# A change to a kernel

A Trainium2 kernel in Tile. Each change is traced through the code before it is run; then its result is given, and at the end why.

## The inputs

From the reference program:

~~~python
D_MODEL = 1024
BATCH = 1
SEQ = 1024
DEPTH = 2
DEC_BATCH = 1
DEC_SEQ = 64
PAST_LEN = 128
CHUNK = 64
N_A = DEPTH // 2
N_B = DEPTH - N_A
RMS_EPS = 1e-5
RW_HEAD = 64
RW_HEADS = D_MODEL // RW_HEAD
D_DECAY_LORA = 64
D_AAA_LORA = 64
D_GATE_LORA = 160
LNX_EPS = 64e-5
HEAD_DIM = 64
N_Q_HEADS = D_MODEL // HEAD_DIM
N_KV_HEADS = 4
GROUP = N_Q_HEADS // N_KV_HEADS
WINDOW = 128
WIN_CHUNKS = WINDOW // CHUNK
ROT_DIM = HEAD_DIM // 4
ROPE_THETA = 500000.0
ATTN_SCALE = 1.0 / math.sqrt(HEAD_DIM)
NEG_INF = -1e30
D_FF = ((8 * D_MODEL // 3 + 255) // 256) * 256
kernel_name = "yoco_rwkv7_swa_sink_stream_step"
_drawn_inputs = setup_inputs
def setup_inputs(seed: int = 0) -> dict:
    key = jax.random.key(seed)
    ks = iter(jax.random.split(key, 48))
    nrm = lambda shape, scale: jax.random.normal(next(ks), shape, jnp.float32) * scale
    gain = lambda shape: 1.0 + nrm(shape, 0.02)
    D = D_MODEL
    KVW = N_KV_HEADS * HEAD_DIM
    QW = N_Q_HEADS * HEAD_DIM
    return {
        "x_prompt": nrm((BATCH, SEQ, D), 1.0),
        "x_sample": nrm((DEC_BATCH, DEC_SEQ, D), 1.0),
        "state_wkv": nrm((N_A, DEC_BATCH, RW_HEADS, RW_HEAD, RW_HEAD), 0.5),
        "state_shift": nrm((N_A, DEC_BATCH, D), 1.0),
        "cache_k": nrm((DEC_BATCH, WINDOW, N_KV_HEADS, HEAD_DIM), 1.0),
        "cache_v": nrm((DEC_BATCH, WINDOW, N_KV_HEADS, HEAD_DIM), 1.0),
        "norm_mix": gain((DEPTH, D)),
        "norm_ffn": gain((DEPTH, D)),
        "rw_mu": jax.random.uniform(next(ks), (N_A, 6, D), jnp.float32),
        "rw_w_rkv": nrm((N_A, 3, D, D), D ** -0.5),
        "rw_w0": -1.5 + nrm((N_A, D), 1.0),
        "rw_w1": nrm((N_A, D, D_DECAY_LORA), D ** -0.5),
        "rw_w2": nrm((N_A, D_DECAY_LORA, D), 0.1 * D_DECAY_LORA ** -0.5),
        "rw_a0": nrm((N_A, D), 0.1),
        "rw_a1": nrm((N_A, D, D_AAA_LORA), D ** -0.5),
        "rw_a2": nrm((N_A, D_AAA_LORA, D), 0.5 * D_AAA_LORA ** -0.5),
        "rw_g1": nrm((N_A, D, D_GATE_LORA), D ** -0.5),
        "rw_g2": nrm((N_A, D_GATE_LORA, D), D_GATE_LORA ** -0.5),
        "rw_k_k": 0.85 + nrm((N_A, D), 0.02),
        "rw_k_a": gain((N_A, D)),
        "rw_r_k": nrm((N_A, RW_HEADS, RW_HEAD), 0.1),
        "rw_lnx_w": gain((N_A, D)),
        "rw_lnx_b": nrm((N_A, D), 0.02),
        "rw_w_o": nrm((N_A, D, D), D ** -0.5),
        "kv_norm": gain((D,)),
        "w_kv": nrm((D, 2 * KVW), D ** -0.5),
        "b_kv": nrm((2 * KVW,), 0.02),
        "w_q": nrm((N_B, D, QW), D ** -0.5),
        "b_q": nrm((N_B, QW), 0.02),
        "attn_sinks": nrm((N_B, N_KV_HEADS, GROUP), 1.0),
        "w_o": nrm((N_B, QW, D), QW ** -0.5),
        "b_o": nrm((N_B, D), 0.02),
        "ffn_w_in": nrm((DEPTH, D, 2 * D_FF), D ** -0.5),
        "ffn_w_out": nrm((DEPTH, D_FF, D), D_FF ** -0.5),
        "norm_final": gain((D,)),
    }
def setup_inputs(seed=0):
    import zlib
    import numpy as np
    out = dict(_drawn_inputs(seed))
    spreads = {}
    factors = {'norm_ffn': 2.966,
     'rw_w1': 6.173,
     'rw_w2': 5.738,
     'rw_k_k': 30.844,
     'rw_lnx_w': 4.653,
     'rw_lnx_b': 4.156,
     'kv_norm': 8.184,
     'b_kv': 8.128,
     'b_q': 8.0,
     'attn_sinks': 64.0,
     'b_o': 16.154,
     'norm_final': 23.221}
    for name, (base, spread) in spreads.items():
        noise = np.random.default_rng([zlib.crc32(name.encode()), seed]).standard_normal(out[name].shape)
        drawn = base * np.exp(spread * noise) if base else spread * noise
        out[name] = __import__('jax').numpy.asarray(drawn.astype(out[name].dtype))
    for name, factor in factors.items():
        out[name] = (out[name] * factor).astype(out[name].dtype)
    return out
~~~

## The kernel

This version passes the check below. Parts that the changes do not touch are left out, as marked.

~~~python
import math
from collections import deque, namedtuple
from contextlib import ExitStack
import concourse.bass as bass
import concourse.tile as tile
from concourse import mybir
from concourse._compat import with_exitstack
F32 = mybir.dt.float32
F32R = mybir.dt.float32r
AF = mybir.ActivationFunctionType
ALU = mybir.AluOpType
AX = mybir.AxisListType
PSUM = bass.MemoryType.PSUM
DRAM = bass.MemoryType.DRAM
EM05 = math.exp(-0.5)
LNX_EPS = 64e-5
def bc(ap, n):
    return ap.unsqueeze(len(ap.shape)).broadcast_to(list(ap.shape) + [n])
def mid(ap, n):
    return ap.unsqueeze(1).broadcast_to([ap.shape[0], n] + list(ap.shape[1:]))
class Two:
    def __init__(self, tc):
        self.tc, self.pe = tc, 0
    def at(self, pe, rest):
        self.pe, self.tc.cur_priority = int(pe * 1000000), int(rest * 1000000)
    def __enter__(self):
        self.rest, self.tc.cur_priority = self.tc.cur_priority, self.pe
    def __exit__(self, *a):
        self.pe, self.tc.cur_priority = self.tc.cur_priority, self.rest
        return False
class Rwkv:
    def __init__(self, tc, sb, ps, cst, scr):
        self.tc, self.nc, self.sb, self.ps, self.c, self.scr = tc, tc.nc, sb, ps, cst, scr
        self.n = 0
        self.two = Two(tc)
    def t(self, shape, tag, bufs=1, dt=F32):
        self.n += 1
        return self.sb.tile(shape, dt, name=f"r_{tag}_{self.n}", tag=tag, bufs=bufs)
    def p(self, shape, tag, bufs):
        self.n += 1
        return self.ps.tile(shape, F32, name=f"p_{tag}_{self.n}", tag=tag, bufs=bufs)
    def pp(self):
        return self.p([128, 512], "rp", 2)
    def pc(self):
        return self.p([128, 512], "rc", 2)
    def mm(self, *a, **k):
        with self.two:
            self.nc.tensor.matmul(*a, **k)
    def tr(self, *a):
        with self.two:
            self.nc.tensor.transpose(*a)
    def tmp(self, n=64):
        return self.t([128, 8, 65], "rt", 3)[:, :, :n]
    def start(self):
        nc = self.nc
        self.W = self.sb.tile([128, 8, 64], F32, name="W", tag="W", bufs=1)
        nc.gpsimd.memset(self.W, 0.0)
    def prep(self, ch):
        nc, c = self.nc, self.c
        V, S, G = nc.vector, nc.scalar, nc.gpsimd
        r = self.t([128, 8, 64], "r_r")
        k = self.t([128, 8, 64], "r_k")
        a = self.t([128, 8, 64], "r_a")
        s = self.t([128, 8, 64], "r_s", 2)
        flat = lambda x: x.rearrange("p a b -> p (a b)")
        for x, n in ((s, "s"), (k, "k"), (a, "a"), (r, "r")):
            nc.sync.dma_start(flat(x), self.scr[n][ch])
        kkr, sq = self.tmp(), self.tmp()
        G.tensor_tensor(out=kkr, in0=k, in1=bc(c["k_k"], 64), op=ALU.mult)
        S.activation(sq, kkr, AF.Square)
        pn = self.pp()[0:64, 0:16].rearrange("p (par j) -> p par j", par=2)
        for j in range(8):
            self.mm(pn[:, :, j], lhsT=sq[:, j, :], rhs=c["bd"][:, 0:128:64], start=True, stop=True)
        n4 = self.t([128, 32], "n4")
        for q in range(4):
# ... lines 76 to 78 left out
        V.reciprocal(out=n4, in_=n4)
        nl = self.t([128, 32], "nl", 3)
        V.transpose(out=nl, in_=n4)
        IP, P = s, self.tmp(65)
# ... lines 83 to 85 left out
        S.activation(IP, s, AF.Exp, scale=-1.0)
        PC = self.t([128, 8], "PC", 3)
        V.tensor_copy(PC, P[:, :, 63])
        AR = self.t([128, 8, 2, 64], "AR", 3)
        BK = self.t([128, 8, 2, 64], "BK")
        V.tensor_tensor(out=AR[:, :, 1, :], in0=r, in1=P, op=ALU.mult)
        kp = self.t([128, 8, 64], "rkr")
        V.scalar_tensor_tensor(out=kp, in0=a, scalar=-1.0, in1=bc(c["k_a"], 64), op0=ALU.add, op1=ALU.mult)
        V.scalar_tensor_tensor(out=kp, in0=kp, scalar=1.0, in1=k, op0=ALU.add, op1=ALU.mult)
        V.tensor_tensor(out=BK[:, :, 1, :], in0=kp, in1=IP, op=ALU.mult)
        V.tensor_tensor(out=a, in0=a, in1=kkr, op=ALU.mult)
        V.tensor_tensor(out=BK[:, :, 0, :], in0=a, in1=IP, op=ALU.mult)
        V.scalar_tensor_tensor(out=AR[:, :, 0, :], in0=kkr, scalar=-1.0, in1=Pex, op0=ALU.mult, op1=ALU.mult)
        G.tensor_tensor(out=kp, in0=kp, in1=r, op=ALU.mult)
        G.tensor_tensor(out=kp, in0=kp, in1=bc(c["r_k"], 64), op=ALU.mult)
        X = self.t([128, 16, 128], "G", 2)
        flat2 = lambda x: x.rearrange("p a b -> p (a b)")
        for g in range(2):
            ps = [self.pp().rearrange("p (a b) -> p a b", a=4) for _ in range(2)]
            for i in range(4):
                for par in range(2):
                    h = slice(64 * par, 64 * par + 64)
                    self.mm(ps[par][:, i, :], lhsT=flat2(BK[h, 4 * g + i]), rhs=flat2(AR[h, 4 * g + i]), start=True, stop=True)
            for par in range(2):
                V.tensor_tensor(out=X[:, 8 * par + 4 * g:8 * par + 4 * g + 4, :], in0=ps[par], in1=mid(c["mask"], 4), op=ALU.mult)
        vf = self.t([128, 8, 64], "vf", 3)
        nc.sync.dma_start(flat(vf), self.scr["v"][ch])
        pb = self.pp()
        self.mm(pb, lhsT=c["bd"], rhs=flat(kp), start=True, stop=True)
        V.tensor_tensor(out=flat(vf), in0=pb, in1=flat(vf), op=ALU.mult)
        return dict(AR=AR, BK=BK, X=X, PC=PC, vf=vf, nl=nl)
    def prep2(self, d):
        nc = self.nc
        V, S = nc.vector, nc.scalar
        AR, X = d["AR"], d["X"]
        d["W"] = self.inverse(X, d["nl"])
        Xh = X.rearrange("p (par j) t -> p j par t", par=2)
        V.tensor_copy(Xh[0:64, :, 0, 0:64], AR[0:64, :, 0, :])
        S.copy(Xh[0:64, :, 1, 0:64], AR[64:128, :, 0, :])
        flat2 = lambda x: x.rearrange("p a b -> p (a b)")
        BT = d["BT"] = self.t([128, 16, 64], "BT")
        ps = [self.pp().rearrange("p (a b) -> p a b", a=8) for _ in range(2)]
        for i in range(8):
            for par in range(2):
                h = slice(64 * par, 64 * par + 64)
                self.tr(ps[par][:, i, :], flat2(d["BK"][h, i]), self.c["id"][h, h])
        for par in range(2):
            S.copy(BT[:, 8 * par:8 * par + 8, :], ps[par])
    def inverse(self, X, nl):
        nc, c = self.nc, self.c
        V, S, G = nc.vector, nc.scalar, nc.gpsimd
        W = self.W
        Xh = X.rearrange("p (par j) t -> p j par t", par=2)
        st = self.t([128, 1024], "f4", 2)
        for q in range(4):
            d = 32 * (q % 2)
            src = Xh[d:d + 32, :, q // 2, d:d + 32].rearrange("p j t -> p t j").unsqueeze(2).broadcast_to([32, 32, 4, 8])
            S.copy(st[32 * q:32 * q + 32].rearrange("p (t g j) -> p t g j", g=4, j=8), src)
        N12 = self.t([128, 8, 32], "in12")
        S.copy(N12[0:32], Xh[0:32, :, 0, 32:64])
        S.copy(N12[64:96], Xh[0:32, :, 1, 32:64])
        NL = self.t([128, 1024], "f4", 2)
        V.transpose(out=NL, in_=st)
        NL = NL.rearrange("p (a b) -> p a b", a=32)
        V.tensor_tensor(out=NL, in0=NL, in1=mid(nl, 32), op=ALU.mult)
        one = NL.rearrange("p a b -> p (a b)")[:, 32:1024:66]
        ev = NL.rearrange("p (a two) b -> p a two b", two=2)
        Z = self.t([128, 1024], "f4", 2).rearrange("p (h c r b) -> p h c r b", h=2, c=4, r=4)
        tm = Z.rearrange("p h c r b -> p (h c r b)")[:, 0:512].rearrange("p (a b) -> p a b", b=32)
        V.tensor_tensor(out=tm, in0=bc(one, 32), in1=ev[:, :, 0, :], op=ALU.mult)
        V.tensor_tensor(out=ev[:, :, 1, :], in0=ev[:, :, 1, :], in1=tm, op=ALU.add)
# ... lines 157 to 170 left out
        XL = Z[:, :, 0]
        q4 = lambda x: x.rearrange("p h r (q f) -> p h (r q) f", f=4)[:, :, :, 0:2]
        V.tensor_copy(q4(XL), q4(Z[:, :, 3]))
        xe = XL.rearrange("p h r (a two) -> p h r a two", two=2)
        tm = Z[:, :, 1, :, 0:16]
        V.tensor_tensor(out=tm, in0=xe[:, :, :, :, 1], in1=one.unsqueeze(1).unsqueeze(1).broadcast_to([128, 2, 4, 16]), op=ALU.mult)
        V.tensor_tensor(out=xe[:, :, :, :, 0], in0=xe[:, :, :, :, 0], in1=tm, op=ALU.add)
        D3 = self.t([128, 3, 8, 32], "ixd")
        XD, WD, QT = D3[:, 0], D3[:, 1], D3[:, 2]
        for h in range(2):
            XO = Z[:, h, 1].rearrange("p a b -> p (a b)")
            V.transpose(out=XO, in_=XL[:, h].rearrange("p a b -> p (a b)"))
        for h in range(2):
            XO = Z[:, h, 1].rearrange("p a b -> p (a b)").rearrange("p (r g j) -> p j r g", r=4, g=4)
            V.tensor_copy(WD.rearrange("p j (r h g) -> p h j r g", r=4, h=2)[:, h], XO)
        V.transpose(out=XD.rearrange("p a b -> p (a b)"), in_=WD.rearrange("p a b -> p (a b)"))
# ... lines 187 to 190 left out
        ps = self.pc()[:, 0:256].rearrange("p (a b) -> p a b", a=8)
        for j in range(8):
            for lo in (0, 64):
                self.mm(ps[lo + 32:lo + 64, j, :], lhsT=N12[lo:lo + 32, j, :], rhs=XD[lo:lo + 32, j, :],
                                 start=True, stop=True)
        S.copy(QT[32:64], ps[32:64])
        V.tensor_copy(QT[96:128], ps[96:128])
        ps = self.pc()[:, 0:256].rearrange("p (a b) -> p a b", a=8)
        for j in range(8):
            for lo in (32, 96):
                self.mm(ps[lo - 32:lo, j, :], lhsT=QT[lo:lo + 32, j, :], rhs=WD[lo:lo + 32, j, :],
                                 start=True, stop=True)
        S.copy(W[0:32, :, 32:64], ps[0:32])
        V.tensor_copy(W[64:96, :, 32:64], ps[64:96])
        return W
    def chain(self, ch, d, M):
        nc = self.nc
        V, S, G = nc.vector, nc.scalar, nc.gpsimd
        sv = self.t([128, 16, 64], "sv")
        nc.sync.dma_start(sv[64:128].rearrange("p a b -> p (a b)"), self.scr["vt"][ch * 64:ch * 64 + 64, :])
        svh = sv.rearrange("p (j par) v -> p j par v", par=2)
        V.tensor_copy(svh[0:64, :, 0, :], M[0:64])
        S.copy(svh[0:64, :, 1, :], M[64:128])
        E = lambda x: x.rearrange("p (a b) -> p a b", a=8)
        Y, U0p = E(self.p([128, 512], "ry", 1)), E(self.pc())
        X, BT, W = d["X"], d["BT"], d["W"]
        heads = [(i, i // 2, slice(64 * (i % 2), 64 * (i % 2) + 64)) for i in range(16)]
        for i, j, h in heads:
            self.mm(U0p[h, j, :], lhsT=X[:, 8 * (i % 2) + j, 0:64], rhs=sv[:, i, :], start=True, stop=True)
        for i, j, h in heads:
            self.mm(Y[h, j, :], lhsT=d["AR"][h, j, 1, :], rhs=M[h, j, :], start=j == 0, stop=False)
        U0 = self.t([128, 8, 64], "yc")
        S.copy(U0, U0p)
        Up = E(self.pc())
        for i, j, h in heads:
            self.mm(Up[h, j, :], lhsT=W[h, j, :], rhs=U0[h, j, :], start=True, stop=True)
        V.tensor_copy(svh[0:64, :, 0, :], Up[0:64])
        S.copy(svh[0:64, :, 1, :], Up[64:128])
        Sp = E(self.pc())
        for i, j, h in heads:
            self.mm(Sp[h, j, :], lhsT=BT[:, 8 * (i % 2) + j, :], rhs=sv[:, i, :], start=True, stop=True)
        for i, j, h in heads:
            self.mm(Y[h, j, :], lhsT=X[:, 8 * (i % 2) + j, 64:128], rhs=sv[:, i, :], start=False, stop=j == 7)
        Mn = self.t([128, 8, 64], "M", 2)
        V.tensor_tensor(out=Mn, in0=Sp, in1=M, op=ALU.add)
        V.tensor_tensor(out=Mn, in0=Mn, in1=bc(d["PC"], 64), op=ALU.mult)
        return Mn, Y
    def post(self, ch, d, Y):
        nc, c = self.nc, self.c
        V, S, G = nc.vector, nc.scalar, nc.gpsimd
        flat = lambda x: x.rearrange("p a b -> p (a b)")
        vf, g = d["vf"], self.t([128, 8, 64], "g")
        nc.sync.dma_start(flat(g), self.scr["g"][ch])
        G.tensor_tensor(out=vf, in0=vf, in1=bc(c["lnx_b"], 64), op=ALU.add)
        G.tensor_tensor(out=vf, in0=vf, in1=g, op=ALU.mult)
        G.tensor_tensor(out=g, in0=g, in1=bc(c["lnx_w"], 64), op=ALU.mult)
        sm = self.t([128, 4, 8], "sm", 2)
        V.tensor_reduce(out=sm[:, 0, :], in_=Y, axis=AX.X, op=ALU.add)
        V.tensor_scalar(out=sm[:, 0, :], in0=sm[:, 0, :], scalar1=-1.0 / 64, scalar2=None, op0=ALU.mult)
        yc = self.t([128, 8, 64], "yc")
        V.tensor_tensor(out=yc, in0=Y, in1=bc(sm[:, 0, :], 64), op=ALU.add)
        S.activation(Y, yc, AF.Square)
        V.tensor_reduce(out=sm[:, 1, :], in_=Y, axis=AX.X, op=ALU.add)
        V.tensor_scalar(out=sm[:, 2, :], in0=sm[:, 1, :], scalar1=1.0 / 64, scalar2=LNX_EPS, op0=ALU.mult, op1=ALU.add)
        G.tensor_tensor(out=sm[:, 3, :], in0=sm[:, 2, :], in1=c["power"], op=ALU.pow)
        G.tensor_tensor(out=yc, in0=yc, in1=bc(sm[:, 3, :], 64), op=ALU.mult)
        for j in range(8):
            self.tr(Y[0:64, j, :], yc[0:64, j, :], c["id"][0:64, 0:64])
            self.mm(Y[64:128, j, :], lhsT=yc[64:128, j, :], rhs=c["id"][64:128, 64:128], start=True, stop=True)
        V.tensor_tensor(out=g, in0=Y, in1=g, op=ALU.mult)
        V.tensor_tensor(out=vf, in0=g, in1=vf, op=ALU.add)
        nc.sync.dma_start(self.scr["z"][ch], flat(vf))
LOW = (2.5, 4.5)
D, T_P, T_S, NCH = 1024, 1024, 64, 17
NF = 22
RMS_EPS = 1e-5
TA, TB, TBJ = 512, 576, 580
SOFF = 516
SCALE = 0.125
VEC = ("norm_mix0 norm_mix1 norm_ffn0 norm_ffn1 kv_norm norm_final mu0 mu1 mu2 mu3 mu4 mu5 "
       "a0 k_k k_a r_k lnx_w lnx_b b_q b_o shift b_kv sinks").split()
RING, EXTRA, EARLY = 11, 4, 13
Pair = namedtuple("Pair", "tag hi lo")
class Dense:
    def __init__(self, tc, sb, ps, c):
        self.tc, self.nc, self.sb, self.ps, self.c = tc, tc.nc, sb, ps, c
        self.n = self.turn = 0
        self.more = self.esb = None
        self.mixed = []
        self.spare, self.early = deque("x" * RING), deque()
    def t(self, shape, tag, bufs, dt=F32, sb=None):
        self.n += 1
        return (sb or self.sb).tile(shape, dt, name=f"{tag}_{self.n}", tag=tag, bufs=bufs)
    def st(self, w=584):
        return self.t([128, w], "st", 4)
    def tmp(self):
        return self.t([128, 580], "es", 4, sb=self.esb) if self.esb else self.st()
    def hx(self):
        return self.t([128, 584], "hx", 8)
    def bank(self):
        self.n += 1
        return self.ps.tile([128, 512], F32, name=f"dp_{self.n}", tag="dp", bufs=3)
    def raw(self):
        return self.t([128, 512], "wr", 3)
    def weight(self, src, rows=128, raw=None):
        return [self.piece(src[:, o:min(o + 512, src.shape[1])], rows, raw) for o in range(0, src.shape[1], 512)]
    def piece(self, src, rows=128, raw=None):
        nc = self.nc
        n = src.shape[1]
        hi, lo = self.t([128, 512], "wh", 6, F32R), self.t([128, 512], "wl", 6, F32R)
        self.turn += 1
        x, h, l = (raw or self.raw)()[:rows, :n], hi[:rows, :n], lo[:rows, :n]
        nc.sync.dma_start(x, src)
        nc.scalar.copy(h, x)
        (nc.gpsimd if self.turn % 3 == 0 else nc.vector).tensor_tensor(out=l, in0=x, in1=h, op=ALU.subtract)
        return h, l
    @staticmethod
    def part(w, o, n):
        h, l = w[o // 512]
        o %= 512
        return h[:, o:o + n], l[:, o:o + n]
    def pair(self, late=False):
        t = (self.early if self.early and not (late and self.spare) else self.spare).popleft()
        pool, bufs = {"x": (self.sb, RING), "m": (self.more, EXTRA), "e": (self.esb, EARLY)}[t]
        return Pair(t, *[self.t([128, 580], t + n, bufs, F32R, pool) for n in "hl"])
    def free(self, *pairs):
        for p in pairs:
            if p.tag != "e":
                self.spare.append(p.tag)
            elif self.esb:
                self.early.append(p.tag)
    def split(self, x, rows=128, eng=None, late=False):
        T = x.shape[1] if len(x.shape) == 2 else x.shape[1] * x.shape[2]
        p = self.pair(late)
        hi, lo = p.hi[:rows, :T], p.lo[:rows, :T]
        if len(x.shape) == 3:
            hi, lo = (y.rearrange("p (c t) -> p c t", t=64) for y in (hi, lo))
        self.nc.scalar.copy(hi, x)
        (eng or self.nc.vector).tensor_tensor(out=lo, in0=x, in1=hi, op=ALU.subtract)
        return p
    def mm(self, ps, parts):
        last = len(parts) - 1
        for i, (wh, wl, xh, xl) in enumerate(parts):
            self.nc.tensor.matmul(ps, lhsT=wh, rhs=xh, start=i == 0, stop=False)
            self.nc.tensor.matmul(ps, lhsT=wh, rhs=xl, start=False, stop=False)
            self.nc.tensor.matmul(ps, lhsT=wl, rhs=xh, start=False, stop=i == last)
    def full(self, src, xs, groups, evac):
        w = self.weight(src)
        for off, n in groups:
            ps = self.bank()[:, :n]
            self.mm(ps, [(*self.part(w, k * 128, 128), x.hi[:, off:off + n], x.lo[:, off:off + n]) for k, x in enumerate(xs)])
            evac(off, n, ps)
    def first(self, ws, xs, groups, evac):
        (off, n), = groups
        ps = [self.bank()[:, :n] for _ in ws]
        for k, x in enumerate(xs):
            for w, p in zip(ws, ps):
                (wh, wl), xh, xl = self.part(w, k * 128, 128), x.hi[:, off:off + n], x.lo[:, off:off + n]
                self.nc.tensor.matmul(p, lhsT=wh, rhs=xh, start=k == 0, stop=False)
                self.nc.tensor.matmul(p, lhsT=wl, rhs=xh, start=False, stop=False)
                self.nc.tensor.matmul(p, lhsT=wh, rhs=xl, start=False, stop=k == 7)
        for j, p in enumerate(ps):
            evac(j, off, n, p)
    def low(self, src, M, tag):
        nc, w = self.nc, self.t([128, 8, 2, M], tag, 1, F32R, self.esb)
        n = min(8, 512 // M)
        for k in range(0, 8, n):
            x, q = self.raw()[:, :n * M], slice(k, k + n)
            nc.sync.dma_start(x, src[:, k * M:k * M + n * M])
            x = x.rearrange("p (k m) -> p k m", m=M)
            nc.scalar.copy(w[:, q, 0, :], x)
            nc.vector.tensor_tensor(out=w[:, q, 1, :], in0=x, in1=w[:, q, 0, :], op=ALU.subtract)
        return w
    def low_banks(self, tag, groups):
        self.n += len(groups)
        return [self.ps.tile([128, 512], F32, name=f"lp_{self.n}_{i}", tag=tag, bufs=2) for i in range(len(groups))]
    def low_step(self, ps, w, k, x, groups):
        M = w.shape[3]
        wk = w[:, k].rearrange("p s m -> p (s m)")
        parts = [(0, 2 * M, x.hi), (0, M, x.lo)] if M <= 64 else [(0, M, x.hi), (M, 2 * M, x.hi), (0, M, x.lo)]
        if k == 7:
            parts.reverse()
        for (o, n), p in zip(groups, ps):
            for i, (a, b, y) in enumerate(parts):
                self.nc.tensor.matmul(p[:b - a, :n], lhsT=wk[:, a:b], rhs=y[:, o:o + n],
                                      start=k == 0 and i == 0, stop=k == 7 and i == len(parts) - 1)
    def low_sum(self, p, M, n):
        t = (self.t([128, 290], "ls", 2, sb=self.esb) if n <= 290 else self.tmp())[:M, :n]
        self.nc.scalar.copy(t, p[M:2 * M, :n])
        self.nc.vector.tensor_tensor(out=t, in0=p[:M, :n], in1=t, op=ALU.add)
        return t
    def behind(self, i, before):
        info = mybir.DependencyInfo(mybir.DependencyClass.Sync, mybir.DependencyReason.DATA)
        self.tc.add_manual_dep(i.ins, before.ins.name, info, reason="order")
    def stack(self, t, x, q):
        n = x.shape[0]
        self.nc.scalar.copy(t[:n, q], x)
        self.nc.vector.tensor_tensor(out=t[n:2 * n, q], in0=x, in1=t[:n, q], op=ALU.subtract)
class Norm:
    def __init__(self, dn, T, fast=False):
        self.dn, self.T, self.fast, self.k = dn, T, fast, 0
        self.blocks = [(b, o, min(128, T - o)) for b, o in enumerate(range(0, T, 128))]
    def add(self, x):
        dn, T, nc, k = self.dn, self.T, self.dn.nc, self.k
        self.k += 1
        if k == 0:
            self.acc = dn.t([128, 584], "lo", 2)
            nc.vector.tensor_tensor(out=self.acc[:, :T], in0=x, in1=x, op=ALU.mult)
            return
        sq = dn.tmp()
        nc.scalar.activation(sq[:, :T], x, AF.Square)
        e = nc.vector if self.fast or k in (2, 4, 6, 7) else nc.gpsimd
        e.tensor_tensor(out=self.acc[:, :T], in0=self.acc[:, :T], in1=sq[:, :T], op=ALU.add)
    def finish(self):
        dn, T, nc, c = self.dn, self.T, self.dn.nc, self.dn.c
        rn = dn.t([128, 8], "rn", 2)
        ps = dn.bank()
        for b, o, n in self.blocks:
            nc.tensor.matmul(ps[:n, b:b + 1], lhsT=self.acc[:, o:o + n], rhs=c["ones"][:, 0:1], start=True, stop=True)
        out = self.rs = dn.t([128, 584], "rstd", 1)
        full = T // 128
        for r, q in ((128, slice(0, full)), (T % 128, slice(full, full + 1))):
            if r and q.stop > q.start:
                nc.scalar.activation(rn[:r, q], ps[:r, q], AF.Sqrt, scale=1.0 / D, bias=c["eps_r"][:r])
                nc.vector.reciprocal(out=rn[:r, q], in_=rn[:r, q])
        dgs = dn.t([128, 584], "lo", 2)
        f, r = 128 * full, T % 128
        nc.vector.tensor_tensor(out=dgs[:, :f].rearrange("p (b q) -> p b q", q=128), in0=mid(c["id"], full), in1=bc(rn[:, 0:full], 128), op=ALU.mult)
        if r:
            nc.vector.tensor_scalar(out=dgs[:r, f:T], in0=c["id"][:r, :r], scalar1=rn[:r, full:full + 1], scalar2=None, op0=ALU.mult)
        yield
        for g, w, n in ((0, f, 128), (f, r, r)):
            if w:
                p = dn.bank()
                nc.tensor.matmul(p[:, :w], lhsT=c["ones"][:n, :], rhs=dgs[:n, g:g + w], start=True, stop=True)
                nc.scalar.copy(out[:, g:g + w], p[:, :w])
def go(job, *sides):
    for _ in job:
        for s in sides:
            next(s, None)
    for s in sides:
        for _ in s:
            pass
def several(n, gen):
    while True:
        for _ in range(n):
            if next(gen, gen) is gen:
                return
        yield
@with_exitstack
def tile_stream_step(ctx: ExitStack, tc: tile.TileContext, I, O):
    nc = tc.nc
    V, S, G = nc.vector, nc.scalar, nc.gpsimd
    cp = ctx.enter_context(tc.tile_pool(name="const", bufs=1))
    sb = ctx.enter_context(tc.tile_pool(name="dense", bufs=1))
    ps = ctx.enter_context(tc.tile_pool(name="psum", bufs=1, space=PSUM))
    dp = ctx.enter_context(tc.tile_pool(name="scratch", bufs=1, space=DRAM))
# ... lines 448 to 451 left out
    def load(half):
        hs = []
        for j in range(8):
            h = dn.hx()
            nc.sync.dma_start(h[:, 1:513], xin[half][:, j, :512])
            if half == "B":
                nc.sync.dma_start(h[:, SOFF + 1:SOFF + 65], xin[half][:, j, 512:576])
                G.memset(h[:, 513:SOFF + 1], 0.0)
            hs.append(h)
        return hs
    def const(n):
        c[n] = cp.tile(list(I[n].shape), F32, name="c_" + n, tag=n)
        nc.sync.dma_start(c[n], I[n])
    for n, w, x in (("eps_r", 1, RMS_EPS), ("power", 8, -0.5)):
        c[n] = cp.tile([128, w], F32, name=n, tag=n)
        G.memset(c[n], x)
    S.activation(cp.tile([128, 1], F32, name="warm", tag="warm"), c["eps_r"], AF.Sqrt)
    hA = load("A")
    const("id")
    vecs = cp.tile([128, 8 * len(VEC)], F32, name="vecs", tag="vecs")
    nc.sync.dma_start(vecs, I["vecs"])
    vec = {n: vecs[:, 8 * i:8 * i + 8] for i, n in enumerate(VEC)}
    c.update({n: vec[n] for n in ("k_k", "k_a", "r_k", "lnx_w", "lnx_b")})
    c["ones"] = cp.tile([128, 128], F32, name="ones", tag="ones")
    G.memset(c["ones"], 1.0)
    mu1 = cp.tile([128, 48], F32, name="mu1", tag="mu1")
    i0 = 8 * VEC.index("mu0")
    V.tensor_scalar(out=mu1, in0=vecs[:, i0:i0 + 48], scalar1=-1.0, scalar2=1.0, op0=ALU.mult, op1=ALU.add)
    scr = {n: dp.tile([NCH, 128, 512], F32, name="s_" + n, tag="s_" + n) for n in ("r", "k", "a", "g", "v", "z", "s")}
    scr["vt"] = dp.tile([NCH * 64, D], F32, name="s_vt", tag="s_vt")
    hlast = cp.tile([128, 8], F32, name="hlast", tag="hlast")
    shout = cp.tile([128, 2, 8], F32, name="shout", tag="shout")
    def put(name, half, j, stg):
        c0 = halves[half][2]
        dst = scr[name][c0:c0 + 8, :, j * 64:j * 64 + 64].rearrange("c p t -> p c t")
        nc.sync.dma_start(dst, stg[:, 0:512].rearrange("p (c t) -> p c t", t=64))
        if half == "B":
            nc.sync.dma_start(scr[name][16, :, j * 64:j * 64 + 64], stg[:, SOFF:SOFF + 64])
    def inputs(half, hs):
# ... lines 491 to 493 left out
        T = TA if half == "A" else TBJ
# ... lines 495 to 506 left out
        for j, h in enumerate(hs):
            if j in pool:
                G.tensor_tensor(out=h[:, 1:T + 1], in0=h[:, 1:T + 1], in1=rs[:, :T], op=ALU.mult)
            else:
                i = V.scalar_tensor_tensor(out=h[:, 1:T + 1], in0=h[:, 1:T + 1], scalar=vec["norm_mix0"][:, j:j + 1], in1=rs[:, :T],
                                           op0=ALU.mult, op1=ALU.mult)
                if half == "A" and j:
                    dn.behind(i, dn.mixed[j - 1])
            if half == "A":
# ... lines 516 to 526 left out
    def mix(hs, m, T, xs, late):
        for j, h in enumerate(hs):
            x = dn.tmp()[:, :T]
            S.activation(x, h[:, 1:T + 1], AF.Identity, scale=mu1[:, 8 * m + j:8 * m + j + 1])
            dn.mixed.append(V.scalar_tensor_tensor(out=x, in0=h[:, 0:T], scalar=vec[f"mu{m}"][:, j:j + 1], in1=x, op0=ALU.mult, op1=ALU.add))
            xs.append(dn.split(x, eng=G if j % (2 if T == TA else 4) else V, late=late))
            yield
    copy_out = {"A": V.tensor_copy, "B": S.copy}
    mixed = {"A": (TA, [(0, 512)]), "B": (TBJ, [(0, 290), (290, 290)])}
    def streamed(hs, half, name, step):
        for k, _ in enumerate(mixes(half, hs, name)):
            yield
            step(k, xs[half + name][k])
            dn.free(xs[half + name][k])
    def decay(half, hs):
        T, groups = mixed[half]
        c0 = halves[half][2]
        ps = dn.low_banks("rp", groups)
        yield from streamed(hs, half, "w", lambda k, x: dn.low_step(ps, low["w1"], k, x, groups))
        y = dn.pair(late=half == "B")
        for (o, n), p in zip(groups, ps):
            x, q = dn.low_sum(p, 64, n), slice(o, o + n)
            S.activation(x, x, AF.Tanh)
            dn.stack(y.hi, x, q)
# ... lines 551 to 553 left out
        def summed(hh, ch, n, sg):
            acc, out = dn.bank(), dn.st()
            for j in range(4):
                nc.tensor.matmul(acc[:, j * n:j * n + n], lhsT=sg[:n, j * 128:j * 128 + 128], rhs=c["tri"][:n, :n], start=True, stop=True)
            copy_out[half](out[:, :4 * n].rearrange("p (c j t) -> p c j t", j=4, t=64), acc[:, :4 * n].rearrange("p (j c t) -> p c j t", j=4, t=64))
            nc.sync.dma_start(scr["s"][ch:ch + n // 64, :, hh * 256:hh * 256 + 256].rearrange("c p f -> p c f"),
                              out[:, :4 * n].rearrange("p (c f) -> p c f", f=256))
# ... lines 561 to 564 left out
        for hh in range(2):
# ... lines 566 to 573 left out
            for b, (o, ch, n) in enumerate(blocks):
                p, sg = dn.bank(), dn.st()
                nc.tensor.matmul(p[:n, :], lhsT=y.hi[:, o:o + n], rhs=wa, start=True, stop=False)
                nc.tensor.matmul(p[:n, :], lhsT=y.lo[:97, o:o + n], rhs=wb[:97], start=False, stop=True)
                S.activation(sg[:n, :512], p[:n, :], AF.Sigmoid)
                if old:
# ... lines 580 to 585 left out
    def rate(half, hs, two):
        T, groups = mixed[half]
        ps = dn.low_banks("rc", groups)
        yield from streamed(hs, half, "a", lambda k, x: dn.low_step(ps, low["a1"], k, x, groups))
        two.append(dn.pair(late=half == "B"))
        y = two[0].hi
        for (o, n), p in zip(groups, ps):
            dn.stack(y, dn.low_sum(p, 64, n), slice(o, o + n))
        yield
        for j in range(8):
            if j % 2 == 0:
# ... lines 597 to 600 left out
                V.tensor_tensor(out=wb[:64], in0=x, in1=wa[:64], op=ALU.subtract)
            stg, m = dn.st(), slice(j % 2 * 128, j % 2 * 128 + 128)
            for o, n in groups:
                p = dn.bank()[:, :n]
                nc.tensor.matmul(p, lhsT=wa[:, m], rhs=y[:, o:o + n], start=True, stop=False)
                nc.tensor.matmul(p, lhsT=wb[:64, m], rhs=y[:64, o:o + n], start=False, stop=True)
                S.activation(stg[:, o:o + n], p, AF.Sigmoid, bias=vec["a0"][:, j:j + 1])
            put("a", half, j, stg)
            yield
    def gate(half, hs, two):
        T, groups = mixed[half]
        pa, pb = (dn.low_banks(t, groups) for t in ("rp", "rc"))
        def step(k, x):
            dn.low_step(pa, low["g1a"], k, x, groups)
            dn.low_step(pb, low["g1b"], k, x, groups)
        yield from streamed(hs, half, "g", step)
        sga, gb = dn.t([128, 584], "lo", 2), two[0].lo
        for (o, n), a, b in zip(groups, pa, pb):
            S.activation(sga[:, o:o + n], a[:, :n], AF.Sigmoid)
            x = dn.low_sum(b, 32, n)
            S.activation(x, x, AF.Sigmoid)
            dn.stack(gb, x, slice(o, o + n))
            S.copy(gb[64:96, o:o + n], x)
        ga = dn.split(sga[:, :T], late=half == "B")
        yield
        for j in range(8):
            if j % 2 == 0:
                x, wa, wb = dn.raw(), *(dn.t([128, 512], t, 6, F32R) for t in ("wh", "wl"))
                a, b = slice(0, 256), slice(256, 512)
                nc.sync.dma_start(x[:, a], I["g2a"][:, j * 128:j * 128 + 256])
                nc.sync.dma_start(x[:32, b], I["g2b"][:, j * 128:j * 128 + 256])
# ... lines 632 to 637 left out
            for o, n in groups:
                p, q = dn.bank()[:, :n], slice(o, o + n)
                nc.tensor.matmul(p, lhsT=wa[:96, 256 + m:256 + m + 128], rhs=gb[:96, q], start=True, stop=False)
                nc.tensor.matmul(p, lhsT=wa[:, m:m + 128], rhs=ga.hi[:, q], start=False, stop=False)
# ... lines 642 to 653 left out
                nc.tensor.transpose(p[:, b * 128:b * 128 + 128], stg[:, b * 128:b * 128 + 128], c["id"])
# ... lines 655 to 660 left out
                nc.tensor.transpose(p[:64, :128], stg[:, SOFF:SOFF + 64], c["id"])
# ... lines 662 to 685 left out
    def all(gen):
        for _ in gen:
            pass
    def take(n, gen):
        for _ in range(n):
            next(gen, None)
            yield
    def both(*gens):
        while [g for g in gens if next(g, g) is not g]:
            yield
    def held(gen):
        for _ in range(8):
            while not dn.spare:
                yield
            next(gen)
            yield
    def wait(n):
        for _ in range(n):
            yield
    def chain(*gens):
        for g in gens:
            yield from g
    def mixed_in(half, get, xs, res):
        T, groups, c0 = halves[half]
        for j in range(8):
            x = get()[:, :T]
            nc.sync.dma_start(x.rearrange("p (c t) -> p c t", t=64),
                              scr["z"][c0:c0 + T // 64, :, j * 64:j * 64 + 64].rearrange("c p t -> p c t"))
            xs.append(dn.split(x))
            nc.sync.dma_start(x, xin[half][:, j, :])
            res.append(x)
            yield
    def mix_out(half, xs, norm):
        T, groups, c0 = halves[half]
        for j, x in enumerate(norm.x):
            dn.full(I["rwo"][j], xs, groups,
                    lambda o, n, p: V.tensor_tensor(out=x[:, o:o + n], in0=p, in1=x[:, o:o + n], op=ALU.add))
            norm.add(x)
            if j == 7:
                dn.free(*xs)
            yield
    def fresh(half, x, fast=False):
        n = Norm(dn, halves[half][0], fast)
        n.x, n.rs = x, None
        return n
    def normed(norm, gain, xs):
        T = norm.T
        if norm.rs is None:
            yield from norm.finish()
            yield
        for j in range(8):
            x = dn.st()[:, :T]
            V.scalar_tensor_tensor(out=x, in0=norm.x[j][:, :T], scalar=vec[gain][:, j:j + 1], in1=norm.rs[:, :T],
                                   op0=ALU.mult, op1=ALU.mult)
            xs.append(dn.split(x, eng=G if j % 2 else V))
            yield
    class Ffn:
        def __init__(self, half, l, x, xs, keep=1):
            self.l, self.x, self.xs, self.keep, self.acts = l, x, xs, keep, {}
            self.T, self.groups, _ = halves[half]
        def up(self, f):
            xs = self.xs
            a, t = dn.pair(), {}
# ... lines 749 to 782 left out
        def main(self):
            for f in range(NF):
                self.up(f)
                if f % 2 == 0 and 0 < f <= NF - 2 * self.keep:
                    all(self.down(f - 2))
                yield
        def rest(self, norm):
            def add(m, _):
                norm.add(self.x[m][:, :self.T])
            for f in range(NF - 2 * self.keep, NF, 2):
                yield from self.down(f, after=add if f == NF - 2 else None)
    def final(half, norm, x, o=0):
        yield from norm.finish()
        rs = norm.rs
        yield
        n = norm.T
        for j in range(8):
            y = x[j][:, o:o + n]
            V.scalar_tensor_tensor(out=y, in0=y, scalar=vec["norm_final"][:, j:j + 1], in1=rs[:, :n], op0=ALU.mult, op1=ALU.mult)
            nc.sync.dma_start(O["y" + half][:, j, o:o + n], y)
            yield
    def prio(p):
        tc.cur_priority = int(p * 1000000)
    prio(0)
    ectx = ExitStack()
    dn.esb = ectx.enter_context(tc.tile_pool(name="early", bufs=1, side="right"))
# ... lines 809 to 811 left out
    first = inputs("A", hA)
# ... lines 813 to 818 left out
    two = {"A": [], "B": []}
# ... lines 820 to 833 left out
    rsb = rctx.enter_context(tc.tile_pool(name="rwkv", bufs=1, side="right"))
# ... lines 835 to 837 left out
    M = rw.t([128, 8, 64], "M", 2)
    G.memset(M, 0.0)
    def recur(chunks, M, base, low):
# ... lines 841 to 843 left out
        for i, ch in enumerate(chunks):
# ... lines 845 to 849 left out
            M, Y = rw.chain(ch, d, M)
# ... lines 851 to 857 left out
    M = recur(range(8), M, 1, LOW[0])
# ... lines 859 to 867 left out
    M = recur(range(8, 16), M, 3, LOW[1])
    nc.sync.dma_start(O["wkv_p"], M.rearrange("p a b -> p (a b)"))
    M = rw.t([128, 8, 64], "M", 2)
    nc.sync.dma_start(M.rearrange("p a b -> p (a b)"), I["s0"])
    M = recur([16], M, 3.5, LOW[1] + 0.4)
# ... lines 873 to 879 left out
    F = Ffn("A", 0, xA, x0)
    all(F.main())
    rctx.close()
    asb = ctx.enter_context(tc.tile_pool(name="attn", bufs=1, side="right"))
    A = Attention(tc, asb, ps, c, dn, vec, I, O)
    dn.more = asb
# ... lines 886 to 903 left out
    F = Ffn("B", 0, xB, x0)
# ... lines 905 to 921 left out
    F = Ffn("A", 1, xA, x0, keep=2)
# ... lines 923 to 931 left out
    F = Ffn("B", 1, xB, x0)
# ... lines 933 to 939 left out
class Attention:
    def __init__(self, tc, sb, ps, c, dn, vec, I, O):
        self.tc, self.nc, self.sb, self.ps, self.c, self.dn, self.vec, self.I, self.O = tc, tc.nc, sb, ps, c, dn, vec, I, O
        nc = self.nc
        t = lambda shape, n: sb.tile(shape, F32, name=n, tag=n, bufs=1)
        self.kT, self.kS = t([128, 2, T_P], "kT"), t([128, 2, 192], "kS")
        self.v, self.vC, self.vS = t([128, 8, 256], "vtok"), t([128, 256], "vC"), t([64, 256], "vS")
        self.swapped = t([128, 576], "swapped")
        nc.gpsimd.memset(self.swapped, 0.0)
        nc.sync.dma_start(self.kS[:, :, 0:128], I["ck"])
        nc.sync.dma_start(self.vC, I["cv"])
        self.n = 0
    def t(self, shape, tag, bufs):
        self.n += 1
        return self.sb.tile(shape, F32, name=f"a_{tag}_{self.n}", tag=tag, bufs=bufs)
    def rope(self, x, dst, T, groups, cs):
        nc, t = self.nc, self.swapped
        for a in (0, 64):
            nc.sync.dma_start(t[a:a + 8, :T], x[a + 8:a + 16, :T])
            nc.sync.dma_start(t[a + 8:a + 16, :T], x[a:a + 8, :T])
        nc.vector.tensor_tensor(out=t[:, :T], in0=t[:, :T], in1=cs[:, 1, :T], op=ALU.mult)
        for o, n, to in dst:
            a, b, y = cs[:, 0, o:o + n], t[:, o:o + n], x[:, o:o + n]
            if len(to.shape) == 3:
                a, b, y = (z.rearrange("p (c t) -> p c t", t=64) for z in (a, b, y))
            nc.gpsimd.tensor_tensor(out=to, in0=y, in1=a, op=ALU.mult)
            nc.vector.tensor_tensor(out=to, in0=to, in1=b, op=ALU.add)
    def angles(self, half, T):
        cs = self.t([128, 2, 576], "cs", 1)
        self.nc.sync.dma_start(cs[:, :, :T], self.I["cs" + half])
        return cs
    def keys(self, half, xs, hv, cs):
        nc, dn, I, O = self.nc, self.dn, self.I, self.O
# ... lines 973 to 983 left out
                nc.tensor.transpose(p[:, b * 128:b * 128 + 128], stg[:, b * 128:b * 128 + 128], self.c["id"])
# ... lines 985 to 987 left out
                nc.tensor.transpose(p[:64, :128], stg[:, 512:576], self.c["id"])
# ... lines 989 to 1010 left out
    def queries(self, half, xs, hv, cs):
        T, groups, _ = hv
        q = self.q = self.t([128, 9, 8, 64], "q", 1)
        yield from self.late(self.I["wq"], 8, xs, groups, "b_q",
                             lambda j, stg: self.rope(stg, [(0, T, q[:, :T // 64, j, :])], T, groups, cs))
    def attend(self, half):
        for i in range(8 if half == "A" else 9):
            self.chunk(half, i, self.q)
    def chunk(self, half, i, q):
        nc, dn, c = self.nc, self.dn, self.c
        V, S, G = nc.vector, nc.scalar, nc.gpsimd
# ... lines 1022 to 1031 left out
        for m in range(2):
            sc = []
            mx = self.t([128, 6, 4], "mx", 2)
            for par in range(2):
                self.n += 1
                p = self.ps.tile([128, 512], F32, name=f"sc_{self.n}", tag="rc", bufs=2)[:, :2 * nk].rearrange("p (a k) -> p a k", a=2)
# ... lines 1038 to 1049 left out
            P = []
# ... lines 1051 to 1061 left out
            po = self.ps.tile([128, 512], F32, name=f"po_{self.n}", tag="ry", bufs=1)[:, :256]
            eTs = []
            for par in range(2):
# ... lines 1065 to 1069 left out
                pt = self.ps.tile([128, 512], F32, name=f"pt_{self.n}", tag="rp", bufs=2).rearrange("p (s g q) -> p s g q", s=2, g=2)
# ... lines 1071 to 1073 left out
                        nc.tensor.transpose(pt[0:n, si, g, :], e[:, g, at:at + n], c["id"])
# ... lines 1075 to 1083 left out
    def outputs(self, hv, xs):
        T, q = hv[0], self.q
        for j in range(8):
            xs.append(self.dn.split(q[:, :T // 64, j, :]))
            yield
    def out(self, xs, x, hv, norm):
        nc, dn, I = self.nc, self.dn, self.I
        T, groups, _ = hv
        for j in range(8):
            dn.full(I["wo"][j], xs, groups,
                    lambda o_, n, p: nc.vector.scalar_tensor_tensor(
                        out=x[j][:, o_:o_ + n], in0=p, scalar=self.vec["b_o"][:, j:j + 1], in1=x[j][:, o_:o_ + n],
                        op0=ALU.add, op1=ALU.add))
            norm.add(x[j][:, :T])
            if j == 7:
                dn.free(*xs)
            yield
# ... lines 1101 to 1105 left out
    tiles = lambda w: w.reshape(8, 128, -1, 128).transpose(2, 1, 0, 3).reshape(-1, 128, 1024)
# ... lines 1107 to 1141 left out
def _constants():
# ... lines 1143 to 1147 left out
    mask = np.tile(np.concatenate([exc, inc], 1), (2, 1))
# ... lines 1149 to 1153 left out
    def cs(pos):
        ang = pos.astype(f32)[:, None] * inv[None, :]
        out = np.zeros((128, 2, len(pos)), f32)
        out[:, 0] = 1
        for b in (0, 8, 64, 72):
            out[b:b + 8, 0], out[b:b + 8, 1] = np.cos(ang).T, np.sin(ang).T * (1 if b % 64 else -1)
        return out
# ... lines 1161 to 1163 left out
_OUT = {"yA": (128, 8, 512), "yB": (128, 8, 576), "wkv_p": (128, 512), "wkv_s": (128, 512), "shift_p": (128, 8), "shift_s": (128, 8),
        "k_p": (128, 2, 128), "k_s": (128, 2, 128), "v_p": (128, 256), "v_s": (128, 256)}
def _unlay(o):
    import numpy as np
    tok = lambda x: x.transpose(2, 1, 0).reshape(-1, D)
    yA, yB = tok(o["yA"]), tok(o["yB"])
    wkv = lambda x: x.reshape(2, 64, 8, 64).transpose(2, 0, 3, 1).reshape(1, 1, 16, 64, 64)
    key = lambda x: x.transpose(2, 1, 0).reshape(1, 128, 4, 64)
    val = lambda x: x.reshape(1, 128, 4, 64)
    sh = lambda x: x.T.reshape(1, 1, D)
    r = (np.concatenate([yA, yB[:512]], 0)[None], yB[512:][None], wkv(o["wkv_p"]), sh(o["shift_p"]), key(o["k_p"]), val(o["v_p"]),
         wkv(o["wkv_s"]), sh(o["shift_s"]), key(o["k_s"]), val(o["v_s"]))
    return tuple(np.ascontiguousarray(x) for x in r)
def kernel(**inputs):
    import concourse.bacc as _bacc
    import concourse.tile as _tile
    from concourse.bass_utils import run_bass_kernel_spmd as _run
    nc = _bacc.Bacc("TRN2", target_bir_lowering=False, num_devices=1)
    arrays = _lay(inputs)
    I = {n: nc.dram_tensor("in_" + n, x.shape, mybir.dt.from_np(x.dtype), kind="ExternalInput").ap() for n, x in arrays.items()}
    O = {n: nc.dram_tensor("out_" + n, s, F32, kind="ExternalOutput").ap() for n, s in _OUT.items()}
    with _tile.TileContext(nc, schedule_with_timeline_sim=True) as tc:
        tile_stream_step(tc, I, O)
    r = _run(nc, [{"in_" + n: x for n, x in arrays.items()}], core_ids=[0])
    return _unlay({n: r.results[0]["out_" + n] for n in _OUT})
~~~

## The check

Each version is built for the chip and then run in the instruction-level simulator with its race detector on. The run must end, and the outputs must be finite and agree with the reference within bounds. A version can fail by a data race, a semaphore race, a deadlock, NaN or inf, wrong values, a read of memory that it has not written, or a refusal by the build. The simulator fills memory that was never written with NaN and refuses most reads of bytes that still belong to an earlier tile. Tile gives a tile its slot at its first write; tiles of one tag take their slots in the order in which the code first writes them, while other ready work may be reordered; a deadlock over slots is found when the kernel is built.

## Change 1, to the kernel above

~~~diff
--- before.py
+++ after.py
@@ -45,7 +45,7 @@
         return self.p([128, 512], "rc", 2)
     def mm(self, *a, **k):
         with self.two:
-            self.nc.tensor.matmul(*a, **k)
+            return self.nc.tensor.matmul(*a, **k)
     def tr(self, *a):
         with self.two:
             self.nc.tensor.transpose(*a)
@@ -124,13 +124,11 @@
         S.copy(Xh[0:64, :, 1, 0:64], AR[64:128, :, 0, :])
         flat2 = lambda x: x.rearrange("p a b -> p (a b)")
         BT = d["BT"] = self.t([128, 16, 64], "BT")
-        ps = [self.pp().rearrange("p (a b) -> p a b", a=8) for _ in range(2)]
-        for i in range(8):
-            for par in range(2):
-                h = slice(64 * par, 64 * par + 64)
-                self.tr(ps[par][:, i, :], flat2(d["BK"][h, i]), self.c["id"][h, h])
-        for par in range(2):
-            S.copy(BT[:, 8 * par:8 * par + 8, :], ps[par])
+        for g in range(2):
+            ps = self.pp()
+            for i in range(4):
+                self.tr(ps[:, 128 * i:128 * i + 128], flat2(d["BK"][:, 4 * g + i]), self.c["id"])
+            S.copy(flat2(BT[:, 8 * g:8 * g + 8, :]), ps)
     def inverse(self, X, nl):
         nc, c = self.nc, self.c
         V, S, G = nc.vector, nc.scalar, nc.gpsimd
@@ -217,20 +215,27 @@
         heads = [(i, i // 2, slice(64 * (i % 2), 64 * (i % 2) + 64)) for i in range(16)]
         for i, j, h in heads:
             self.mm(U0p[h, j, :], lhsT=X[:, 8 * (i % 2) + j, 0:64], rhs=sv[:, i, :], start=True, stop=True)
-        for i, j, h in heads:
-            self.mm(Y[h, j, :], lhsT=d["AR"][h, j, 1, :], rhs=M[h, j, :], start=j == 0, stop=False)
+        out = lambda j, par: Y[64 * (j % 2):64 * (j % 2) + 64, j // 2 * 2 + par, :]
+        def seen(par):
+            h = slice(64 * par, 64 * par + 64)
+            return [self.mm(out(j, par), lhsT=d["AR"][h, j, 1, :], rhs=M[h, j, :], start=par == 0 and j < 2, stop=False) for j in range(8)]
+        even = seen(0)
         U0 = self.t([128, 8, 64], "yc")
         S.copy(U0, U0p)
         Up = E(self.pc())
         for i, j, h in heads:
             self.mm(Up[h, j, :], lhsT=W[h, j, :], rhs=U0[h, j, :], start=True, stop=True)
+        odd = seen(1)
+        info = mybir.DependencyInfo(mybir.DependencyClass.Sync, mybir.DependencyReason.DATA)
+        self.tc.add_manual_dep(odd[0].ins, even[-1].ins.name, info, reason="rows")
         V.tensor_copy(svh[0:64, :, 0, :], Up[0:64])
         S.copy(svh[0:64, :, 1, :], Up[64:128])
         Sp = E(self.pc())
         for i, j, h in heads:
-            self.mm(Sp[h, j, :], lhsT=BT[:, 8 * (i % 2) + j, :], rhs=sv[:, i, :], start=True, stop=True)
-        for i, j, h in heads:
-            self.mm(Y[h, j, :], lhsT=X[:, 8 * (i % 2) + j, 64:128], rhs=sv[:, i, :], start=False, stop=j == 7)
+            self.mm(Sp[h, j, :], lhsT=BT[:, i, :], rhs=sv[:, i, :], start=True, stop=True)
+        for q in range(0, 8, 2):
+            for j, par in ((q, 0), (q + 1, 0), (q, 1), (q + 1, 1)):
+                self.mm(out(j, par), lhsT=X[:, 8 * par + j, 64:128], rhs=sv[:, 2 * j + par, :], start=False, stop=q == 6 and par == 1)
         Mn = self.t([128, 8, 64], "M", 2)
         V.tensor_tensor(out=Mn, in0=Sp, in1=M, op=ALU.add)
         V.tensor_tensor(out=Mn, in0=Mn, in1=bc(d["PC"], 64), op=ALU.mult)
@@ -254,9 +259,8 @@
         V.tensor_scalar(out=sm[:, 2, :], in0=sm[:, 1, :], scalar1=1.0 / 64, scalar2=LNX_EPS, op0=ALU.mult, op1=ALU.add)
         G.tensor_tensor(out=sm[:, 3, :], in0=sm[:, 2, :], in1=c["power"], op=ALU.pow)
         G.tensor_tensor(out=yc, in0=yc, in1=bc(sm[:, 3, :], 64), op=ALU.mult)
-        for j in range(8):
-            self.tr(Y[0:64, j, :], yc[0:64, j, :], c["id"][0:64, 0:64])
-            self.mm(Y[64:128, j, :], lhsT=yc[64:128, j, :], rhs=c["id"][64:128, 64:128], start=True, stop=True)
+        for q in range(0, 8, 2):
+            self.tr(flat(Y[:, q:q + 2, :]), flat(yc[:, q:q + 2, :]), c["id"])
         V.tensor_tensor(out=g, in0=Y, in1=g, op=ALU.mult)
         V.tensor_tensor(out=vf, in0=g, in1=vf, op=ALU.add)
         nc.sync.dma_start(self.scr["z"][ch], flat(vf))
~~~

### Trace

1. The hunks.
- `mm`: returns the matmul; no buffer.
- `prep2`: four-slot full transposes of `BK[:, 4g+i]` into one "rp" bank per g; `BT` slot order changes.
- `chain`, first part: `Y` ("ry", one bank) is written through `out(j, par)`, in two runs `even` and `odd`, with a manual edge.
- `chain`, second part: `Sp` reads `BT[:, i, :]`; the closing `Y` matmuls use `out`, in a new order with a new `stop`.
- `post`: four 128×128 transposes from `yc` into `Y` replace eight transposes and eight identity matmuls.

2. `BT` layout. `BK` is [128, 8, 2, 64]; partition = 64·par + channel. `flat2(BK[:, j])` is [128, 128] with column = 64·s + t. Its transpose has partition 64·s + t and column 64·par + channel. For g=0, i=0: `ps[:, 0:128]` holds j=0; i=3: `ps[:, 384:512]` holds j=3. For g=1, i=3: j=7 at columns 384:512. `S.copy(flat2(BT[:, 8g:8g+8, :]), ps)` puts column 128·i + 64·par + c at slot 8g + 2i + par = 2j + par. In `heads`, j = i//2 and par = i%2, so i = 2j + par. Does `BT[:, i, :]` give the old `BT[:, 8*par + j, :]`? Head i=0 reads (j 0, par 0), i=5 reads slot 5 = (j 2, par 1), i=15 reads slot 15 = (j 7, par 1). The partition meaning (s, t) is as before. `Sp` receives the same operands.

3. "rp" bank in `prep2`. Four fp32 transposes of 128 columns fill 512 columns, one bank, all of it written before the copy reads it. All use 128 rows, so one row tile. Each bank now has one reader and is released after it, so the demand on the two "rp" slots falls from two at once to one. The removed block held no manual waits; `S.copy` depends on the transposes through the tile. Operands: SBUF fp32 in, PSUM fp32 out, `c["id"]` whole, the same form as `nc.tensor.transpose(p[:, b*128:...], stg[...], c["id"])`. `BT[:, 8g:8g+8, :]` is contiguous, so `flat2` merges it.

4. `out(j, par)`. Partitions 64·(j%2) onward, slot j//2·2 + par. (0,0): 0:64, slot 0. (1,0): 64:128, slot 0. (0,1): 0:64, slot 1. (5,1): 64:128, slot 5. (6,0): 0:64, slot 6. (7,1): 64:128, slot 7. Sixteen pairs map onto sixteen distinct blocks and cover the 128 × 512 bank. The `lhsT` is [64, 64] at partitions `h`, `rhs=M[h, j, :]` starts at the same partition, and the output starts at 0 or 64, which are legal tile positions.

5. Written-bits. `start=par == 0 and j < 2` is true for (0,0) and (1,0) only. The Trainium skill, "PSUM — Partial Sum Buffer", states that a first matmul clears the bits of the whole bank on the quadrants it writes, that a later matmul overwrites where the bit is clear and adds where it is set, and that groups with disjoint columns can share one start. (0,0) clears quadrants 0–1; (1,0) clears quadrants 2–3 and leaves 0–1 alone. (2,0) finds slot 2 clear on 0:64 and overwrites; so do (3,0) to (7,0). In `odd`, slots 1, 3, 5, 7 are clear in both halves and are overwritten. The `Up` and `Sp` matmuls in between carry `start=True` but target "rc" banks, and a start clears only its own bank. The closing sixteen matmuls find all bits set and add.

6. Could the scheduler move a non-start matmul ahead of its clearing matmul? The operands of all eight `even` matmuls, `AR` and `M`, and the bank become ready together, and `Two` gives them rising priority in code order. `odd[0]` is held behind `even[-1]` by the manual edge. The rest of `odd` write the same bank of the same tile later in the code, and Tile keeps two TensorE instructions on one bank in queue order. The passing code also rested on one start per half, but the closing fact here is that queue order.

7. Row tiles. `even` reads partitions 0:64, `odd` reads 64:128, and now both write the same quadrants of the "ry" bank: (0,0) and (0,1) both land on partitions 0:64. The PSUM page warns that different row tiles writing one bank × quadrant together collide. `add_manual_dep(odd[0].ins, even[-1].ins.name, info)` is of class `Sync`, so `odd[0]` waits for `even[-1]` to complete. The Trainium skill, "TensorE: Matmul & The Clock Gate", states that matmuls start and end in program order, so completion of `even[-1]` covers j = 0..6, and `odd[1..7]` start after `odd[0]`. The argument order matches `Dense.behind`: later instruction first, name of the earlier second. `mm` now returns the object whose `.ins` is used. No cycle arises: `even[-1]` depends on nothing after it.

8. Neighbours of `odd`. Before it stand the `Up` matmuls in an "rc" bank. After it come the `Sp` matmuls, which wait on both copies into `svh`, and then the closing `Y` matmuls with 128 rows. These use the full array rows, which overlap the rows of `odd`, and sixteen `Sp` matmuls stand between them in code order.

9. Closing matmuls. q=0: (0,0), (1,0), (0,1), (1,1); q=6: (6,0), (7,0), (6,1), (7,1). `X[:, 8*par + j, 64:128]` and `sv[:, 2*j + par, :]` equal the old `X[:, 8*(i%2)+j]` and `sv[:, i]`. `stop` is set on (6,1), the last write to 0:64, and on (7,1), the last write to 64:128: one start and one stop per half, as in the old form.

10. `post` statistics. Each (partition, slot) row of `Y` holds 64 values of one token and one head, so `tensor_reduce(axis=AX.X)` still gives per-head mean and variance; `c["power"]` is the constant −0.5 everywhere. No per-channel vector is applied before the transposes.

11. Final transposes. `yc[:, q:q+2, :]` has partition 64·a + t (j = q + a) and column 64·par + v. The transpose has partition 64·par + v and column 64·a + t, so `Y[64*par + v, q + a, t]` holds head (q + a, par). For q=0, a=1, par=0: source (1,0) sat at partitions 64:128, slot 0, and lands at 0:64, slot 1. For q=6, a=0, par=1: source at 0:64, slot 7, lands at 64:128, slot 6. This is the layout `Y[h, j, :]` with channel on partitions that `g` and `vf` use. The transposes read `yc` in SBUF after GpSimd's multiply and overwrite `Y` after `S.activation(Y, ...)` and its reduce, all tile dependencies. Four of them fill the bank before `V.tensor_tensor(out=g, in0=Y, ...)`.

12. Parts of `recur`, `prep` and `inverse` are left out; the printed lines that write or read `BT` and `Y` are in `prep2`, `chain` and `post`. No tile grows.

13. Weighing. The index maps of `BT` and `Y` close by hand, the bits give overwrite then add on every block, and slot demand does not rise. The riskiest new access is `odd` writing the "ry" bank from row tile 64 on quadrants that `even` writes from row tile 0; the `Sync` edge from `even[-1]` to `odd[0]` closes it. A remaining possibility is a bank conflict flagged between `odd` and its neighbours. The version is expected to pass.

Verdict before the run: it passes the check (chance of passing: 82 in 100).

### Result

The version failed with a data race.

~~~text
PsumBankConflict: PSUM bank conflict (core 0): PE WRITE(p_ry_55_2823) and the earlier PE WRITE(p_ry_55_2823) both use PSUM bank 7, partitions 0-31, and nothing orders them: the earlier instruction is PE instruction #1050 and engine PE is only synchronized with PE instructions through #1028. PSUM collision: two Tensor Engine matmuls from different row tiles (stationary operands at SBUF partitions 0 and 64, tiling mode 64x64) write the same PSUM bank quadrant (partitions 0-63 and 0-63) without ordering. The PE array runs different row tiles of one tiling mode concurrently; on trn2 this is NRT error 1004 (PSUM_COLLISION) at 4 or more fp32 columns per matmul and silently wrong sums at 1-2 columns.
Prior Instruction I-2847 :  PE Matmult out=[dt.float32@p_ry_55_2823_set+384:[[512, 64], [1, 64]]] in=[dt.float32@r_M_1_2525_set+384:[[512, 64], [1, 64]], dt.float32@r_AR_13_2562_set+832:[[1024, 64], [1, 64]]] start_tensor_calc=False stop_tensor_calc=False tile_size=(64, 64) tile_position=(0, 0) 
Current Instruction I-2868 :  PE Matmult out=[dt.float32@p_ry_55_2823_set+64:[[512, 64], [1, 64]]] in=[dt.float32@r_M_1_2525_set+32768:[[512, 64], [1, 64]], dt.float32@r_AR_13_2562_set+65600:[[1024, 64], [1, 64]]] start_tensor_calc=False stop_tensor_calc=False tile_size=(64, 64) tile_position=(64, 0) 
~~~

## Trying a fix

Prior I-2847 reads `M` and `AR` at partition 0, slot 6, and writes column 384 = slot 6: it is `even[6]`. Current I-2868 reads `M` at partition 64 (32768) and writes column 64 = slot 1: it is `odd[0]`. Both write partitions 0-63 of the "ry" bank from row tiles 0 and 64. PE is synchronized only through #1028, before #1050, so the `add_manual_dep` line supplied no completion wait here, contrary to steps 7 and 13; queue order alone does not separate row tiles. The new `out(j, par)` with `h` operands set this off. The repair can supply a real wait or a common row tile. `sv[0:64, 2*j+1]` already holds the odd `M`; copying odd `AR` to partitions 0:64 lets every such matmul use row tile 0 without any wait.

~~~diff
--- before.py
+++ after.py
@@ -217,8 +217,10 @@
             self.mm(U0p[h, j, :], lhsT=X[:, 8 * (i % 2) + j, 0:64], rhs=sv[:, i, :], start=True, stop=True)
         out = lambda j, par: Y[64 * (j % 2):64 * (j % 2) + 64, j // 2 * 2 + par, :]
-        def seen(par):
-            h = slice(64 * par, 64 * par + 64)
-            return [self.mm(out(j, par), lhsT=d["AR"][h, j, 1, :], rhs=M[h, j, :], start=par == 0 and j < 2, stop=False) for j in range(8)]
-        even = seen(0)
+        R1 = self.t([128, 8, 64], "yc")
+        S.copy(R1[0:64], d["AR"][64:128, :, 1, :])
+        for j in range(8):
+            self.mm(out(j, 0), lhsT=d["AR"][0:64, j, 1, :], rhs=M[0:64, j, :], start=j < 2, stop=False)
+        for j in range(8):
+            self.mm(out(j, 1), lhsT=R1[0:64, j, :], rhs=sv[0:64, 2 * j + 1, :], start=False, stop=False)
         U0 = self.t([128, 8, 64], "yc")
         S.copy(U0, U0p)
@@ -226,7 +228,4 @@
         for i, j, h in heads:
             self.mm(Up[h, j, :], lhsT=W[h, j, :], rhs=U0[h, j, :], start=True, stop=True)
-        odd = seen(1)
-        info = mybir.DependencyInfo(mybir.DependencyClass.Sync, mybir.DependencyReason.DATA)
-        self.tc.add_manual_dep(odd[0].ins, even[-1].ins.name, info, reason="rows")
         V.tensor_copy(svh[0:64, :, 0, :], Up[0:64])
         S.copy(svh[0:64, :, 1, :], Up[64:128])
~~~

All sixteen early `Y` matmuls now read partitions 0:64, so no two row tiles of that mode share the bank; queue order keeps the clearing starts first. `R1` borrows the single "yc" slot, so no space is added, and `U0` waits for its matmuls. These need only the bank that the previous `post` frees, which the even ones needed already. The copies of `M` in `sv` are overwritten only after these reads. A slot deadlock through the left-out parts of `recur` or a second hidden fault remains possible. Chance of passing: 85 in 100.

The patched version passed the check.

The pass confirms that the `Y` race is gone. The patch cures it: the `Y` matmuls before `Up` share row tile 0; it was not run on a chip. `U0` now waits in the single "yc" slot for the odd matmuls, so `Up` can no longer overlap them. The forecast's "need only the bank" is false: the odd matmuls also wait for `R1` and for `M` in `sv`.

## Why change 1 failed

The deciding rule comes from the message, and the Trainium skill, "PSUM — Partial Sum Buffer", agrees: different row tiles of one tiling mode must not write one bank × quadrant together. Before the change `Y[h, j, :]` was safe because row tile `h` wrote only partitions `h`. A likely reason that the manual edge gave no wait is that both its ends are on TensorE, where Tile supplies queue order only; the message does not name the mechanism.

On a chip. It is exposed too: with 64 columns per matmul an overlap raises error 1004 (not run on a chip).

The trace in hindsight. Step 7 found the hazard and closed it wrongly: the edge "is of class `Sync`, so `odd[0]` waits for `even[-1]` to complete." It assumed that the class name produces a semaphore wait between two TensorE instructions. Step 6 had already written that Tile keeps two TensorE instructions on one bank "in queue order", which does not keep row tiles from running concurrently. Listing what `odd[0]` waits for through another engine would have shown the gap: it reads only `AR` and `M`, and the `Up` matmuls before it in the code wait on `S.copy(U0, U0p)`, which does not depend on `even`. Step 6's "held behind" holds at most as queue order.

Step 13 repeated the false closure. Its residual doubt, `odd` against its neighbours, was not what the message reported. The index maps of steps 2, 4 and 11 recount correctly, and the patched version keeps them.

To carry over. When a change makes matmuls from different row tiles of one tiling mode write the same PSUM bank × quadrant, look for a completion wait or an explicit drain between the two runs, for example a wait that passes through another engine, or bring the operands onto one row tile. A manual edge from one matmul to another did not supply that wait here.
